# A change to a kernel

A Trainium2 kernel in Tile. Each change is traced through the code before it is run; then its result is given, and at the end why.

## The inputs

From the reference program:

~~~python
D_MODEL = 1024
BATCH = 1
SEQ = 128
DEPTH = 1
DEC_BATCH = 1
DEC_SEQ = 2048
PAST_LEN = 128
GRID_W = 64
D_MIX = D_MODEL
D_CONV = D_MIX // 2
D_MLSTM = D_MIX - D_CONV
N_HEADS = 4
HEAD_DIM = D_MLSTM // N_HEADS
N_GATES = 4 * N_HEADS
D_IN = 3 * D_CONV + 4 * D_MLSTM + N_GATES
D_FF = ((8 * D_MODEL // 3 + 127) // 128) * 128
CHUNK = 128
EPS = 1e-6
kernel_name = 'hymba_conv_mlstm_diffusion_step'
_drawn_inputs = setup_inputs
def setup_inputs(seed: int = 0) -> dict:
    key = jax.random.key(seed)
    ks = jax.random.split(key, 24)
    nrm = lambda k, shape, scale: scale * jax.random.normal(k, shape, jnp.float32)
    forget_bias = jnp.linspace(3.0, 6.0, N_HEADS)
    gate_offset = jnp.zeros((4, N_HEADS), jnp.float32).at[1].set(forget_bias).at[3].set(forget_bias)
    return {
        'x_prompt': nrm(ks[0], (BATCH, SEQ, D_MODEL), 1.0),
        'x_sample': nrm(ks[1], (DEC_BATCH, DEC_SEQ, D_MODEL), 1.0),
        'state_C': nrm(ks[2], (DEC_BATCH, DEPTH, 2, N_HEADS, HEAD_DIM, HEAD_DIM), 0.5),
        'state_n': nrm(ks[3], (DEC_BATCH, DEPTH, 2, N_HEADS, HEAD_DIM), 0.5),
        'state_m': nrm(ks[4], (DEC_BATCH, DEPTH, 2, N_HEADS), 1.0),
        'c': nrm(ks[5], (DEC_BATCH, D_MODEL), 1.0),
        'c_ctx': nrm(ks[6], (D_MODEL,), 1.0),
        'w_mod': nrm(ks[7], (DEPTH, D_MODEL, 6 * D_MODEL), D_MODEL ** -0.5),
        'b_mod': nrm(ks[8], (DEPTH, 6 * D_MODEL), 0.02),
        'norm1': 1.0 + nrm(ks[9], (DEPTH, D_MODEL), 0.02),
        'w_in': nrm(ks[10], (DEPTH, D_MODEL, D_IN), D_MODEL ** -0.5),
        'b_gate': gate_offset + nrm(ks[11], (DEPTH, 4, N_HEADS), 0.1),
        'conv_sc_w': nrm(ks[12], (DEPTH, 3, D_CONV), 3 ** -0.5),
        'conv_sc_b': nrm(ks[13], (DEPTH, D_CONV), 0.02),
        'mh_norm': 1.0 + nrm(ks[14], (DEPTH, D_MLSTM), 0.02),
        'w_out': nrm(ks[15], (DEPTH, D_MIX, D_MODEL), D_MIX ** -0.5),
        'norm2': 1.0 + nrm(ks[16], (DEPTH, D_MODEL), 0.02),
        'w_up': nrm(ks[17], (DEPTH, D_MODEL, 2 * D_FF), D_MODEL ** -0.5),
        'conv_ffn_w': nrm(ks[18], (DEPTH, 3, 2 * D_FF), 3 ** -0.5),
        'conv_ffn_b': nrm(ks[19], (DEPTH, 2 * D_FF), 0.02),
        'w_down': nrm(ks[20], (DEPTH, D_FF, D_MODEL), D_FF ** -0.5),
        'final_norm': 1.0 + nrm(ks[21], (D_MODEL,), 0.02),
    }
def setup_inputs(seed=0):
    import zlib
    import numpy as np
    out = dict(_drawn_inputs(seed))
    spreads = {}
    factors = {'state_C': 8.0,
     'state_n': 8.0,
     'state_m': 8.0,
     'conv_sc_b': 6.361,
     'mh_norm': 8.0,
     'norm2': 5.013,
     'conv_ffn_b': 6.142,
     'final_norm': 2.752}
    for name, (base, spread) in spreads.items():
        noise = np.random.default_rng([zlib.crc32(name.encode()), seed]).standard_normal(out[name].shape)
        drawn = base * np.exp(spread * noise) if base else spread * noise
        out[name] = __import__('jax').numpy.asarray(drawn.astype(out[name].dtype))
    for name, factor in factors.items():
        out[name] = (out[name] * factor).astype(out[name].dtype)
    return out
~~~

## The kernel

This version passes the check below. Parts that the changes do not touch are left out, as marked.

~~~python
from contextlib import ExitStack
from itertools import chain, islice
import numpy as np
import concourse.bass as bass
import concourse.tile as tile
from concourse import mybir
from concourse._compat import with_exitstack
F32 = mybir.dt.float32
F32R = mybir.dt.float32r
AF = mybir.ActivationFunctionType
ALU = mybir.AluOpType
AX = mybir.AxisListType
PSUM = bass.MemoryType.PSUM
DRAM = bass.MemoryType.DRAM
P = 128
D = 1024
KT = 8
NCH = 17
T = NCH * P
NL = 16
H = 4
GW = 64
FT = 22
EPS = 1e-6
QS = 128 ** -0.5
NEG = -1.0e30
WN = 1056
BL = [(i, min(384, T - i)) for i in range(0, T, 384)]
BA = (0, 1, 2)
BB = (3, 4, 5)
def bc(ap, shape):
    return ap.to_broadcast(shape)
def chunks(b):
    t0, n = BL[b]
    return range(t0 // P, (t0 + n) // P)
def spans(t0, t1):
    return [(a, b, v) for a, b, v in ((t0, min(t1, P), 0), (max(t0, P), t1, 1)) if a < b]
@with_exitstack
def hymba_kernel(ctx: ExitStack, tc: tile.TileContext, I, O):
    nc = tc.nc
    V, S, G, PE, Q = nc.vector, nc.scalar, nc.gpsimd, nc.tensor, nc.sync
    dr = ctx.enter_context(tc.tile_pool(name="dr", bufs=1, space=DRAM))
    cst = ctx.enter_context(tc.tile_pool(name="cst", bufs=1))
    hp_ = ctx.enter_context(tc.tile_pool(name="hp", bufs=3))
    wp = ctx.enter_context(tc.tile_pool(name="wp", bufs=4))
    xp = ctx.enter_context(tc.tile_pool(name="xp", bufs=2))
    pa = ctx.enter_context(tc.tile_pool(name="pa", bufs=4, space=PSUM))
    pst = ctx.enter_context(tc.tile_pool(name="pst", bufs=1, space=PSUM))
    kD = dr.tile([H, P, T], F32, name="kD")
    qD = dr.tile([H, P, T], F32, name="qD")
    oD = dr.tile([H, P, T], F32, name="oD")
    vD = dr.tile([NCH, P, H, 129], F32, name="vD")
    sD = dr.tile([2, NL, P, 2, 2, 129], F32, name="sD")
    nD = dr.tile([NCH * H, 2, 2, P], F32, name="nD")
    yD = dr.tile([KT, P, T], F32, name="yD")
    xD = dr.tile([KT, P, T], F32, name="xD")
    eD = dr.tile([2 * FT, P, P], F32, name="eD")
    def const(name, src, shape, pool=cst):
        t = pool.tile(shape, F32, name=name)
        Q.dma_start(t, src)
        return t
    cs = const("cs", I["cc"], [P, KT, 2])
    ident = cst.tile([P, P], F32, name="ident")
    ones = cst.tile([P, P], F32, name="ones")
    V.memset(ones, 1.0)
    mhalf = cst.tile([P, 4], F32, name="mhalf")
    V.memset(mhalf, -0.5)
    csil = cst.tile([P, KT, 2], F32, name="csil")
    S.activation(csil, cs, AF.Silu)
    modT = cst.tile([P, 48, 2], F32, name="modT")
    ab = cst.tile([P, 2, KT, 2], F32, name="ab")
    rc = cst.tile([P, NCH], F32, name="rc")
    bmod = cst.tile([P, 48], F32, name="bmod")
    nrm = cst.tile([P, 3, KT], F32, name="nrm")
    def load_w(src, n=1024):
        st = wp.tile([P, WN], F32, name="wst", bufs=2)
        Q.dma_start(st[:, :n], src)
        wh = wp.tile([P, WN], F32R, name="wh")
        S.activation(wh[:, :n], st[:, :n], AF.Copy)
        wl = wp.tile([P, WN], F32R, name="wl")
        for a in (0, n // 2):
            G.tensor_sub(wl[:, a:a + n // 2], st[:, a:a + n // 2], wh[:, a:a + n // 2].bitcast(F32))
        return wh, wl
    def affine(n, k0, k1):
        s0 = 8 if n == 0 else 32
        V.scalar_tensor_tensor(ab[:, n, k0:k1], modT[:, s0 + k0:s0 + k1, :], 1.0,
                               bc(nrm[:, n, k0:k1, None], [P, k1 - k0, 2]), op0=ALU.add, op1=ALU.mult)
    def inv_rms(ss, n, r):
        nch = (n + P - 1) // P
        ps = pst.tile([P, 512], F32, name="st")
        for i in range(nch):
            w = min(P, n - i * P)
            PE.matmul(ps[:w, i:i + 1], ss[:, i * P:i * P + w], ones[:, 0:1], start=True, stop=True)
        for i0, i1, w in ((0, n // P, P), (n // P, nch, n % P)):
            if i0 < i1 and w:
                V.tensor_scalar(r[:w, i0:i1], ps[:w, i0:i1], 1.0 / D, EPS, op0=ALU.mult, op1=ALU.add)
                G.tensor_tensor(r[:w, i0:i1], r[:w, i0:i1], mhalf[:w, i0:i1], op=ALU.pow)
    def spread(r, n):
        ps = pst.tile([P, 512], F32, name="st")
        for i in range((n + P - 1) // P):
            w = min(P, n - i * P)
            PE.matmul(ps[:, i * P:i * P + w], bc(r[:w, i:i + 1], [w, P]), ident[:w, :w], start=True, stop=True)
        return ps
    def load_x(b, src, pool, name, bufs):
        t0, n = BL[b]
        xt = []
        for kh in range(2):
            x = pool.tile([P, 4, 384], F32, name=name, bufs=bufs)
            Q.dma_start(x[:, :, :n], src[4 * kh:4 * kh + 4, :, t0:t0 + n].rearrange("k p t -> p k t"))
            xt.append(x)
        return xt
    def rcol(b):
        t0, n = BL[b]
        return rc[:, t0 // P:(t0 + n) // P]
    def squares(b, xt):
        n = BL[b][1]
        ss = sqp.tile([P, 384], F32, name="ss")
        for k in range(KT):
            x = xt[k // 4][:, k % 4, :n]
            if k == 0:
                S.activation(ss[:, :n], x, AF.Square)
                continue
            sq = sqp.tile([P, 384], F32, name="sq")
            S.activation(sq[:, :n], x, AF.Square)
            V.tensor_add(ss[:, :n], ss[:, :n], sq[:, :n])
        return ss
    def apply(b, xt, norm):
        t0, n = BL[b]
        rb = spread(rcol(b), n)
        hH = hp_.tile([P, KT, 384], F32R, name="hH")
        hL = hp_.tile([P, KT, 384], F32R, name="hL")
        sh = 0 if norm == 0 else 24
        for k in range(KT):
            x = xt[k // 4][:, k % 4]
            for a, e, v in spans(t0, t0 + n):
                a, e = a - t0, e - t0
                V.scalar_tensor_tensor(x[:, a:e], x[:, a:e], ab[:, norm, k, v:v + 1], rb[:, a:e],
                                       op0=ALU.mult, op1=ALU.mult)
                sv = modT[:, sh + k, v:v + 1]
                if k % 2 == 0:
                    S.activation(hH[:, k, a:e], x[:, a:e], AF.Identity, bias=sv)
                    V.scalar_tensor_tensor(hL[:, k, a:e], x[:, a:e], sv, hH[:, k, a:e].bitcast(F32),
                                           op0=ALU.add, op1=ALU.subtract)
                else:
                    S.activation(x[:, a:e], x[:, a:e], AF.Identity, bias=sv)
                    S.activation(hH[:, k, a:e], x[:, a:e], AF.Copy)
                    G.tensor_sub(hL[:, k, a:e], x[:, a:e], hH[:, k, a:e].bitcast(F32))
        return hH, hL
    def make_h(b, src, norm):
        return apply(b, load_x(b, src, xp, "xt", 2), norm)
    def gemm(w, h, n):
        (wh, wl), (hH, hL) = w, h
        acc = pa.tile([P, 512], F32, name="acc")
        for k in range(KT):
            w_h, w_l = wh[:, k * P:(k + 1) * P], wl[:, k * P:(k + 1) * P]
            PE.matmul(acc[:, :n], w_h, hH[:, k, :n], start=(k == 0), stop=False)
            PE.matmul(acc[:, :n], w_h, hL[:, k, :n], start=False, stop=False)
            PE.matmul(acc[:, :n], w_l, hH[:, k, :n], start=False, stop=(k == KT - 1))
        return acc
    with ExitStack() as ph1:
        sqp = ph1.enter_context(tc.tile_pool(name="sqp", bufs=2))
        rp = ph1.enter_context(tc.tile_pool(name="rp", bufs=4))
        gp = ph1.enter_context(tc.tile_pool(name="gp", bufs=1))
        pm = ph1.enter_context(tc.tile_pool(name="pm", bufs=1, space=PSUM))
        maskN = gp.tile([P, 2, P], F32, name="maskN")
        bgate = gp.tile([P, 16], F32, name="bgate")
        scw = gp.tile([P, 4, 4], F32, name="scw")
        mhn = gp.tile([P, 4], F32, name="mhn")
        gates = gp.tile([P, NCH, 16], F32, name="gates")
        def load_vg(j):
            return [load_w(I["w_vg"][j, kk], WN) for kk in range(2)]
        def vg(blocks, hs, ws):
            for b in blocks:
                hH, hL = hs[b]
                for j in range(2):
                    for c in chunks(b):
                        o = c * P - BL[b][0]
                        acc = pa.tile([P, 512], F32, name="acc")
                        for k in range(KT):
                            w_h, w_l = (x[:, (k % 4) * 264:(k % 4 + 1) * 264] for x in ws[2 * j + k // 4])
                            a_h, a_l = hH[:, k, o:o + P], hL[:, k, o:o + P]
                            PE.matmul(acc[:, :264], a_h, w_h, start=(k == 0), stop=False)
                            PE.matmul(acc[:, :264], a_h, w_l, start=False, stop=False)
                            PE.matmul(acc[:, :264], a_l, w_h, start=False, stop=(k == KT - 1))
                        r = rp.tile([P, 2, 129], F32, name="rv")
                        G.memset(r[:, :, 128:129], 1.0)
                        S.activation(r[:, :, :P], acc[:, :256].rearrange("p (h d) -> p h d", h=2), AF.Copy)
                        Q.dma_start(vD[c][:, 2 * j:2 * j + 2], r)
                        V.tensor_add(gates[:, c, j * 8:(j + 1) * 8], acc[:, 256:264],
                                     bgate[:, j * 8:(j + 1) * 8])
                        yield
        def head(w, b, h, hs, dst, func, scale):
            t0, n = BL[b]
            acc = gemm(w, hs[b], n)
            r = rp.tile([P, 384], F32, name="row")
            S.activation(r[:, :n], acc[:, :n], func, scale=scale)
            Q.dma_start(dst[h][:, t0:t0 + n], r[:, :n])
        def heads(blocks, hs, w0, dst, func, scale, by_block=False):
            if by_block:
                ws = [load_w(I["w_in"][w0 + h]) for h in range(H)]
# ... lines 201 to 210 left out
        def shortconv(blocks, hs):
            for m in range(4):
                wc, wx, wb = (load_w(I["w_in"][o + m]) for o in (4, 8, 0))
                for b in blocks:
                    t0, n = BL[b]
                    acc = gemm(wc, hs[b], n)
                    cr = rp.tile([P, 384], F32, name="cr", bufs=2)
# ... lines 218 to 221 left out
                    yr = rp.tile([P, 384], F32, name="yr", bufs=2)
# ... lines 223 to 236 left out
        def out_proj(grps):
            for grp in grps:
                ys, sss = [], []
                for b in grp:
                    t0, n = BL[b]
                    yH = hp_.tile([P, KT, 384], F32R, name="hH")
                    yL = hp_.tile([P, KT, 384], F32R, name="hL")
                    for kh in range(2):
                        yt = xp.tile([P, 4, 384], F32, name="xt")
                        Q.dma_start(yt[:, :, :n], yD[4 * kh:4 * kh + 4, :, t0:t0 + n].rearrange("k p t -> p k t"))
                        for k in range(4):
                            S.activation(yH[:, 4 * kh + k, :n], yt[:, k, :n], AF.Copy)
                            V.tensor_sub(yL[:, 4 * kh + k, :n], yt[:, k, :n], yH[:, 4 * kh + k, :n].bitcast(F32))
                    ys.append((yH, yL))
                    sss.append(sqp.tile([P, 384], F32, name="ss"))
                for m in range(KT):
                    w = load_w(I["w_out"][m])
                    for b, y, ss in zip(grp, ys, sss):
                        t0, n = BL[b]
                        xr = rp.tile([P, 384], F32, name="row")
                        Q.dma_start(xr[:, :n], I["x"][m][:, t0:t0 + n])
                        acc = gemm(w, y, n)
                        for a, e, v in spans(t0, t0 + n):
# ... lines 260 to 265 left out
                        else:
                            sq = sqp.tile([P, 384], F32, name="sq")
# ... lines 268 to 270 left out
                for b, ss in zip(grp, sss):
                    inv_rms(ss, BL[b][1], rcol(b))
        def run(g, side=None, every=1):
            for i, _ in enumerate(g):
                if side and i % every == 0:
                    next(side, None)
        hs = {}
        with tc.tile_pool(name="start", bufs=1) as stp:
            def mod_pe(mt):
                st = stp.tile([P, 1024], F32, name="wm", bufs=5)
                Q.dma_start(st, I["w_mod"][mt])
                ps = pa.tile([P, 512], F32, name="acc")
                for k in range(KT):
                    PE.matmul(ps[:, :P], st[:, k * P:(k + 1) * P], bc(csil[:, k, None, :], [P, 64, 2]),
                              start=(k == 0), stop=(k == KT - 1))
                V.tensor_scalar(modT[:, mt, :], ps[:, :2], bmod[:, mt:mt + 1], None, op0=ALU.add)
            def mods(k0, k1):
                for k in range(k0, k1):
                    mod_pe(8 + k)
                    mod_pe(k)
                    affine(0, k, k + 1)
            Q.dma_start(bmod, I["b_mod"])
            Q.dma_start(nrm, I["norms"])
            Q.dma_start(ident, I["ident"])
            ws = load_vg(0)
            mods(0, 2)
            xs = {3: load_x(3, I["x"], xp, "xt", 2)}
            ss = squares(3, xs[3])
            mods(2, 5)
            inv_rms(ss, 384, rcol(3))
            mods(5, 8)
            hs[3] = apply(3, xs[3], 0)
            ws += load_vg(1)
            Q.dma_start(bgate, I["b_gate"].to_broadcast([P, 16]))
            Q.dma_start(scw, I["conv_sc_w"])
            Q.dma_start(mhn, I["mh_norm"])
            Q.dma_start(maskN, I["maskN"])
            cB = stp.tile([P, 2, 1024], F32, name="cB")
            Q.dma_start(cB.rearrange("p v f -> p (v f)"), I["cr"].to_broadcast([P, 2048]))
            S.activation(cB, cB, AF.Silu)
            def mod_dve():
                for mt in range(16, 48):
                    st = stp.tile([P, 1024], F32, name="wm", bufs=5)
                    Q.dma_start(st, I["w_modr"][mt - 16])
                    t = stp.tile([P, 2], F32, name="mt", bufs=2)
                    for v in range(2):
                        jk = pm.tile([P, 2, 512], F32, name="y")
                        V.scalar_tensor_tensor(jk.rearrange("p a b -> p (a b)"), st, 1.0, cB[:, v], op0=ALU.mult, op1=ALU.mult,
                                               accum_out=t[:, v:v + 1])
                    V.tensor_scalar(modT[:, mt, :], t, bmod[:, mt:mt + 1], None, op0=ALU.add)
                    if mt == 39:
                        affine(1, 0, KT)
                    yield
            def prep(b):
                xs[b] = load_x(b, I["x"], stp, "xs", 4)
                ss = squares(b, xs[b])
                yield
                inv_rms(ss, BL[b][1], rcol(b))
                yield
                hs[b] = apply(b, xs[b], 0)
                yield
            def first_stats():
                for b in BA:
                    ss = squares(b, load_x(b, I["x"], xp, "xt", 2))
                    yield
                    inv_rms(ss, BL[b][1], rcol(b))
                    yield
            side = chain(first_stats(), mod_dve())
            run(vg((3,), hs, ws), prep(4), 2)
            run(vg((4,), hs, ws), prep(5), 2)
            run(vg((5,), hs, ws))
            run(heads(BB, hs, 16, kD, AF.Copy, 1.0), side, 2)
            run(heads(BB, hs, 12, qD, AF.Copy, QS), side, 2)
            run(shortconv(BB, hs), side)
            run(side)
# ... lines 346 to 349 left out
        ml = ph1.enter_context(tc.tile_pool(name="ml", bufs=1))
        WG, EM, AC = range(3)
        def row_scans(ls, ir, groups, m_in, dst):
            b = gt.tile([P, P], F32, name="rb")
            a = gt.tile([P, P], F32, name="ra")
            am = gt.tile([P, P], F32, name="rm")
            e = gt.tile([P, 2], F32, name="re")
# ... lines 357 to 367 left out
            dec = gt.tile([P, 2], F32, name="rd")
            nl = gt.tile([P, 2], F32, name="rl")
# ... lines 370 to 374 left out
            o = gt.tile([P, 3, P], F32, name="ro")
            wi = gt.tile([P, P], F32, name="rw")
# ... lines 377 to 388 left out
        def gate_phase():
            ic = gt.tile([P, 136], F32, name="ic")
            fc = gt.tile([P, 136], F32, name="fc")
# ... lines 392 to 396 left out
            e = gt.tile([P, 136], F32, name="fe")
# ... lines 398 to 402 left out
            ls = gt.tile([P, P], F32, name="ls")
            ir = gt.tile([P, P], F32, name="ir")
            for t, o in ((fc, ls), (ic, ir)):
                ps = pm.tile([P, 512], F32, name="S")
                PE.transpose(ps[:, :P], t[:, :P], ident)
                V.tensor_copy(o, ps[:, :P])
            sm0 = gt.tile([1, 8], F32, name="sm0")
            Q.dma_start(sm0, I["state_m"])
            def lat_m(e):
                yield
                ps = pm.tile([P, 512], F32, name="S")
                for i in range(2):
                    PE.matmul(ps[0:1, i * P:(i + 1) * P], e[:, i:i + 1], ident, start=True, stop=True)
                er = gt.tile([1, 2, 2, NL, H], F32, name="er")
                V.tensor_copy(er.rearrange("o a d c h -> o (a d c h)"), ps[0:1, :256])
                mi = gt.tile([1, 2, NL, H], F32, name="mi")
# ... lines 419 to 429 left out
                ps = pm.tile([P, 512], F32, name="S")
                PE.matmul(ps[:, 0:1], mi.rearrange("o d c h -> o (d c h)"), ones[0:1, 0:1],
                          start=True, stop=True)
                mc = gt.tile([P, 1], F32, name="mc")
# ... lines 434 to 437 left out
            cols = ml.tile([P, 3, P], F32, name="cols")
            ps = pm.tile([P, 512], F32, name="S")
# ... lines 440 to 442 left out
            ps = pm.tile([P, 512], F32, name="S")
            PE.matmul(ps[:, :P], bc(dec[:, 0:1], [P, P]), ident, start=True, stop=True)
            decB = ml.tile([P, P], F32, name="decB")
            V.tensor_copy(decB, ps[:, :P])
            ls2 = gt.tile([64, P], F32, name="ls2")
            ir2 = gt.tile([64, P], F32, name="ir2")
            zc = gt.tile([P, 1], F32, name="zc")
            V.memset(zc, 0.0)
            def ctx_m(e):
                return zc
                yield
            for t, oo in ((fc, ls2), (ic, ir2)):
                ps = pm.tile([P, 512], F32, name="S")
                for d in range(2):
                    PE.matmul(ps[32 * d:32 * d + 4, d * P:(d + 1) * P], t[:, 128 + 4 * d:132 + 4 * d],
                              ident, start=True, stop=True)
                for d in range(2):
                    V.tensor_copy(oo[32 * d:32 * d + 4], ps[32 * d:32 * d + 4, d * P:(d + 1) * P])
            o2, _, nl2 = yield from row_scans(ls2, ir2, [(0, 4), (32, 36)], ctx_m, nD[:H])
            yield
            colc = ml.tile([P, 3, 8], F32, name="colc")
            for d in range(2):
                ps = pm.tile([P, 2, 512], F32, name="y")
                Q.dma_start(O["m"][d, :, None], nl2[32 * d:32 * d + 4, 1:2])
                for i in range(3):
                    PE.matmul(ps[:, d, 4 * i:4 * i + 4], o2[32 * d:32 * d + 4, i],
                              ident[32 * d:32 * d + 4, 32 * d:32 * d + 4], start=True, stop=True)
                V.tensor_copy(colc[:, :, 4 * d:4 * d + 4], ps[:, d, :12].rearrange("p (i h) -> p i h", h=4))
            return cols, colc, decB
        def colsel(cols, kind, c, hp):
            a = cols[:, kind].rearrange("p (d r) -> p d r", d=2)
            return a[:, :, c * 4 + 2 * hp:c * 4 + 2 * hp + 2].rearrange("p d h -> p h d")
        def load2(pool, name, src, c, hp):
            t = pool.tile([P, 2, P], F32, name=name, bufs=3)
            Q.dma_start(t, src[2 * hp:2 * hp + 2, :, c * P:(c + 1) * P].rearrange("h p t -> p h t"))
            return t
        def load_v(c, hp):
            v2 = ml.tile([P, 2, 129], F32, name="v2", bufs=4)
            Q.dma_start(v2, vD[c][:, 2 * hp:2 * hp + 2])
            return v2
        class Sums:
            def __init__(self, c, hp):
                self.c, self.hp = c, hp
            def load(self):
                self.k2, self.v2 = load2(ml, "k2", kD, self.c + 1, self.hp), load_v(self.c + 1, self.hp)
            def first(self):
                c, hp = self.c, self.hp
                wg = colsel(colc if c < 0 else cols, WG, max(c, 0), hp)
                ps = pm.tile([P, 512], F32, name="S")
                for h in range(2):
                    PE.transpose(ps[:, h * P:(h + 1) * P], self.k2[:, h], ident)
                self.kT = ml.tile([P, 256], F32, name="kT", bufs=2)
                S.activation(self.kT, ps[:, :256], AF.Copy)
                self.vw = ml.tile([P, 2, 2, 129], F32, name="vw", bufs=2)
                V.tensor_tensor(self.vw, bc(self.v2[:, :, None, :], [P, 2, 2, 129]),
                                bc(wg[:, :, :, None], [P, 2, 2, 129]), op=ALU.mult)
            def second(self):
                c, hp = self.c, self.hp
                pk = pm.tile([P, 2, 512], F32, name="y")
                for h in range(2):
                    PE.matmul(pk[:, h, :258], self.kT[:, h * P:(h + 1) * P],
                              self.vw[:, h].rearrange("p d n -> p (d n)"), start=True, stop=True)
                if c < 0:
                    so = ml.tile([P, 2, 2, 129], F32, name="sb", bufs=4)
                    S.activation(so.rearrange("p h d n -> p h (d n)"), pk[:, :, :258], AF.Copy)
                    Q.dma_start(O["s"][:, 2 * hp:2 * hp + 2], so)
                    return
                sb = sbs[hp]
                S.activation(sb[:, :, 0, :], pk[:, :, :129], AF.Copy)
                if c:
                    nsb = ml.tile([P, 2, 2, 129], F32, name="sb", bufs=4)
                    for h in range(2):
                        r = 64 + c * 4 + 2 * hp + h
                        V.scalar_tensor_tensor(nsb[:, h, 1, :], sb[:, h, 1, :], decB[:, r:r + 1],
                                               pk[:, h, 129:258], op0=ALU.mult, op1=ALU.add)
                    sbs[hp] = nsb
                Q.dma_start(sD[hp, c], sb)
            def third(self):
                pass
        class Mix:
            def __init__(self, c, hp):
                self.c, self.hp = c, hp
                self.cols = colc if c < 0 else cols
            def load(self):
                c, hp = self.c, self.hp
                self.k2, self.v2 = load2(ml, "k2", kD, c + 1, hp), load_v(c + 1, hp)
                self.q2 = load2(mb, "q2", qD, c + 1, hp)
                self.R = mb.tile([P, 2, 2, 2, P], F32, name="R", bufs=3)
                r0 = (c + 1) * H + 2 * hp
                Q.dma_start(self.R.rearrange("p h k d t -> p (h k d t)"),
                            nD[r0:r0 + 2].rearrange("h k d t -> (h k d t)")[None, :].to_broadcast([P, 1024]))
                if c >= 0:
                    self.sb = ml.tile([P, 2, 2, 129], F32, name="sb", bufs=4)
                    Q.dma_start(self.sb, sD[hp, c])
            def first(self):
                c, hp, R = self.c, self.hp, self.R
                W = R[:, :, 0]
                psS = pm.tile([P, 512], F32, name="S")
# ... lines 541 to 547 left out
                if c >= 0:
                    self.qs = mb.tile([P, 2, 2, P], F32, name="qs", bufs=2)
                    V.tensor_tensor(self.qs, R[:, :, 1], bc(self.q2[:, :, None, :], [P, 2, 2, P]), op=ALU.mult)
                V.tensor_tensor(W, bc(psS[:, :256].rearrange("p (h t) -> p h t", h=2)[:, :, None, :],
                                      [P, 2, 2, P]), W, op=ALU.mult)
            def second(self):
                c, hp, sf = self.c, self.hp, sfs[self.hp]
                self.o2 = load2(mb, "o2", oD, c + 1, hp)
                y = pm.tile([P, 2, 512], F32, name="y")
                for h in range(2):
                    for d in range(2):
                        o = y[:, h, d * 129:(d + 1) * 129]
                        if c >= 0:
                            PE.matmul(o, self.qs[:, h, d], sf[:, h] if d == 0 else self.sb[:, h, 1],
                                      start=True, stop=False)
                        PE.matmul(o, self.R[:, h, 0, d], self.v2[:, h], start=c < 0, stop=True)
                if 0 <= c < NL - 1:
                    for h in range(2):
                        r = c * 4 + 2 * hp + h
                        V.scalar_tensor_tensor(sf[:, h], sf[:, h], decB[:, r:r + 1], self.sb[:, h, 0],
                                               op0=ALU.mult, op1=ALU.add)
                yv = y[:, :, :258].rearrange("p h (d n) -> p h d n", d=2)
                den = mb.tile([P, 2, 2], F32, name="den", bufs=2)
                V.tensor_tensor(den, yv[:, :, :, 128], colsel(self.cols, EM, max(c, 0), hp), op=ALU.max)
                V.scalar_tensor_tensor(den, yv[:, :, :, 128], -1.0, den, op0=ALU.mult, op1=ALU.max)
                V.reciprocal(den, den)
                hv = self.hv = mb.tile([P, 2, P], F32, name="hv", bufs=3)
                ss = mb.tile([P, 2], F32, name="hss", bufs=2)
                sj = mb.tile([P, P], F32, name="sj", bufs=2)
                for h in range(2):
                    S.activation(hv[:, h], yv[:, h, 0, :P], AF.Copy, scale=den[:, h, 0:1])
                    V.scalar_tensor_tensor(hv[:, h], yv[:, h, 1, :P], den[:, h, 1:2], hv[:, h],
                                           op0=ALU.mult, op1=ALU.add)
                    S.activation(sj, hv[:, h], AF.Square, accum_out=ss[:, h:h + 1])
                V.tensor_scalar(ss, ss, 1.0 / P, EPS, op0=ALU.mult, op1=ALU.add)
                G.tensor_tensor(ss, ss, mhalf[:, :2], op=ALU.pow)
                for h in range(2):
                    S.activation(hv[:, h], hv[:, h], AF.Copy, scale=ss[:, h:h + 1])
            def third(self):
                c, hp, o2 = self.c, self.hp, self.o2
                psT = pst.tile([P, 512], F32, name="st")
                for h in range(2):
                    PE.transpose(psT[:, h * P:(h + 1) * P], self.hv[:, h], ident)
                for h in range(2):
                    V.scalar_tensor_tensor(o2[:, h], psT[:, h * P:(h + 1) * P], mhn[:, 2 * hp + h:2 * hp + h + 1], o2[:, h],
                                           op0=ALU.mult, op1=ALU.mult)
                t0 = (c + 1) * P
                Q.dma_start(yD[4 + 2 * hp:6 + 2 * hp, :, t0:t0 + P].rearrange("h d t -> d h t"), o2)
# ... lines 596 to 610 left out
        with tc.tile_pool(name="gt", bufs=1) as gt:
# ... lines 612 to 622 left out
        mb = ph1.enter_context(tc.tile_pool(name="mb", bufs=1))
        sbs, sfs = [], []
        for hp in range(2):
            sb = ml.tile([P, 2, 2, 129], F32, name="sb", bufs=4)
            Q.dma_start(sb[:, :, 1, :], I["state"][:, 1, 2 * hp:2 * hp + 2, :])
            sbs.append(sb)
            sf = mb.tile([P, 2, 129], F32, name=f"sf{hp}")
# ... lines 630 to 636 left out
        last = out_proj(((4, 5),))
# ... lines 638 to 641 left out
    NU = 1088
    with ExitStack() as ph3:
        ff = ph3.enter_context(tc.tile_pool(name="ff", bufs=2))
        pd = ph3.enter_context(tc.tile_pool(name="pd", bufs=3, space=PSUM))
        class Half:
            def __init__(self, hf):
                self.hf, self.blocks, self.g0 = hf, (BA, BB)[hf], hf * NU
                self.hs, self.xa = {}, None
            def load_xa(self):
                self.xa = ff.tile([P, KT, NU], F32, name="xa", bufs=1)
                for m in range(KT):
                    Q.dma_start(self.xa[:, m], xD[m][:, self.g0:self.g0 + NU])
            def up(self, mts):
                ws = [load_w(I["w_up"][mt]) for mt in mts]
                raws = [ff.tile([P, 1152], F32, name="raw") for mt in mts]
# ... lines 657 to 672 left out
            def conv(self, mt, raw):
                t = ff.tile([P, NU], F32, name="tt")
# ... lines 675 to 677 left out
                def tap(o, i, w):
                    V.scalar_tensor_tensor(o, i, w, o, op0=ALU.mult, op1=ALU.add)
# ... lines 680 to 688 left out
            def raws(self, j):
                if j:
                    return [self.up((mt,))[0] for mt in (j, FT + j)]
                return self.up((j, FT + j))
            def glu(self, j, raws=None):
                ta, tg = (self.conv(mt, raw) for mt, raw in zip((j, FT + j), raws or self.raws(j)))
                S.activation(tg, tg, AF.Silu)
                V.tensor_mul(ta, ta, tg)
                uH = ff.tile([P, NU], F32R, name="uH", bufs=3)
                uL = ff.tile([P, NU], F32R, name="uL", bufs=3)
                S.activation(uH, ta, AF.Copy)
                V.tensor_sub(uL, ta, uH.bitcast(F32))
                return uH, uL
            def down(self, js, us, last=False):
                xa, g0 = self.xa, self.g0
                ws = [load_w(I["w_down"][j]) for j in js]
                end = len(js) - 1
                fins = []
                def finish(o, n, fin):
                    r = xp.tile([P, 4], F32, name="fr")
                    V.tensor_add(fin[:, 2, :n], fin[:, 2, :n], fin[:, 3, :n])
                    inv_rms(fin[:, 2], n, r)
                    rb = spread(r, n)
                    for m in range(KT):
                        V.scalar_tensor_tensor(xa[:, m, o:o + n], xa[:, m, o:o + n], nrm[:, 2, m:m + 1],
                                               rb[:, :n], op0=ALU.mult, op1=ALU.mult)
                        Q.dma_start(O["y"][m][:, g0 + o:g0 + o + n], xa[:, m, o:o + n])
                for o, n in ((0, 384), (384, 352), (736, 352)):
                    fin = xp.tile([P, 4, 384], F32, name="xt") if last else None
                    for m in range(KT):
                        acc = pd.tile([P, 512], F32, name="dn")
                        mm = slice(m * P, (m + 1) * P)
                        for i, ((wh, wl), (uH, uL)) in enumerate(zip(ws, us)):
                            PE.matmul(acc[:, :n], wh[:, mm], uH[:, o:o + n], start=(i == 0), stop=False)
                            PE.matmul(acc[:, :n], wh[:, mm], uL[:, o:o + n], start=False, stop=False)
                            PE.matmul(acc[:, :n], wl[:, mm], uH[:, o:o + n], start=False, stop=(i == end))
                        for a, e, v in spans(g0 + o, g0 + o + n):
                            a, e = a - g0, e - g0
                            gate = modT[:, 40 + m, v:v + 1]
                            if self.hf and end == 0 and m % 2:
                                tmp = xp.tile([P, 4, 384], F32, name="xt")[:, 0, :e - a]
                                S.activation(tmp, acc[:, a - o:e - o], AF.Copy, scale=gate)
                                G.tensor_add(xa[:, m, a:e], xa[:, m, a:e], tmp)
                            else:
                                V.scalar_tensor_tensor(xa[:, m, a:e], acc[:, a - o:e - o], gate, xa[:, m, a:e],
                                                       op0=ALU.mult, op1=ALU.add)
                        if last:
                            p = m % 2
                            q = fin[:, p + 2 if m < 2 else p, :n]
                            S.activation(q, xa[:, m, o:o + n], AF.Square)
                            if m > 1:
                                (G if p else V).tensor_add(fin[:, p + 2, :n], fin[:, p + 2, :n], q)
                    if last:
                        if fins:
                            finish(*fins.pop())
                        fins.append((o, n, fin))
                if last:
                    finish(*fins.pop())
        def halves(h0):
            due = None
            for hf in range(2):
                t = Half(hf)
                t.hs[t.blocks[0]] = h0
                u = [t.glu(0)]
                if due:
                    due()
                t.load_xa()
                t.down((0,), u)
                for j in range(1, 19, 2):
                    u = [t.glu(j), t.glu(j + 1)]
                    t.down((j, j + 1), u)
                u = [t.glu(19), t.glu(20)]
                r = t.raws(21)
                if hf:
                    u.append(t.glu(21, r))
                    t.down((19,), u[:1])
                else:
                    t.down((19,), u[:1])
                    h0 = make_h(BB[0], xD, 1)
                    u.append(t.glu(21, r))
                due = lambda t=t, u=u: t.down((20, 21), u[1:], last=True)
            due()
        halves(h0)
_SHAPES = {"y": (KT, P, T), "s": (P, H, 2, 129), "m": (2, H)}
def _layout(x_prompt, x_sample, state_C, state_n, state_m, c, c_ctx, w_mod, b_mod, norm1, w_in, b_gate,
            conv_sc_w, conv_sc_b, mh_norm, w_out, norm2, w_up, conv_ffn_w, conv_ffn_b, w_down, final_norm):
    def tiles(w):
        n = w.shape[1] // P
        return w.reshape(KT, P, n, P).transpose(2, 1, 0, 3).reshape(n, P, KT * P)
    def cols(*a):
        return np.stack([v.reshape(-1, P).T for v in a], -1)
    w = w_in[0]
# ... lines 781 to 808 left out
def kernel(**inputs):
# ... lines 810 to 814 left out
    ins = {k[3:]: nc.dram_tensor(k, a.shape, mybir.dt.from_np(a.dtype), kind="ExternalInput").ap()
           for k, a in arrays.items()}
    outs = {k: nc.dram_tensor(f"out_{k}", s, F32, kind="ExternalOutput").ap() for k, s in _SHAPES.items()}
# ... lines 818 to 830 left out
~~~

## The check

Each version is built for the chip and then run in the instruction-level simulator with its race detector on. The run must end, and the outputs must be finite and agree with the reference within bounds. A version can fail by a data race, a semaphore race, a deadlock, NaN or inf, wrong values, a read of memory that it has not written, or a refusal by the build. The simulator fills memory that was never written with NaN and refuses most reads of bytes that still belong to an earlier tile. Tile gives a tile its slot at its first write; tiles of one tag take their slots in the order in which the code first writes them, while other ready work may be reordered; a deadlock over slots is found when the kernel is built. The race detector takes semaphore waits and drains, with what follows from them, as order. Queue order serves between TensorE's matmuls and transposes, except in the row-tile case below; on another engine it does not order a compute instruction's write after an earlier compute instruction's read, whatever the distance. It also counts as data races, when nothing orders them, two engines on one PSUM bank and 32-partition quadrant, reads included; two matmuls from different row tiles of one tiling mode into one bank and quadrant; and two Pool instructions in which different Q7 cores both read or both write the same 16 partitions, the cores being counted from each operand's start partition. A wait on an engine's compute instruction covers its earlier compute instructions. Most reads of SBUF or PSUM bytes last written under another tensor's name are refused, padding included.

## Change 1, to the kernel above

~~~diff
--- before.py
+++ after.py
@@ -104,9 +104,9 @@
     def load_x(b, src, pool, name, bufs):
         t0, n = BL[b]
         xt = []
-        for kh in range(2):
-            x = pool.tile([P, 4, 384], F32, name=name, bufs=bufs)
-            Q.dma_start(x[:, :, :n], src[4 * kh:4 * kh + 4, :, t0:t0 + n].rearrange("k p t -> p k t"))
+        for k in range(0, KT, 2):
+            x = pool.tile([P, 2, 384], F32, name=name, bufs=bufs)
+            Q.dma_start(x[:, :, :n], src[k:k + 2, :, t0:t0 + n].rearrange("k p t -> p k t"))
             xt.append(x)
         return xt
     def rcol(b):
@@ -116,7 +116,7 @@
         n = BL[b][1]
         ss = sqp.tile([P, 384], F32, name="ss")
         for k in range(KT):
-            x = xt[k // 4][:, k % 4, :n]
+            x = xt[k // 2][:, k % 2, :n]
             if k == 0:
                 S.activation(ss[:, :n], x, AF.Square)
                 continue
@@ -131,7 +131,7 @@
         hL = hp_.tile([P, KT, 384], F32R, name="hL")
         sh = 0 if norm == 0 else 24
         for k in range(KT):
-            x = xt[k // 4][:, k % 4]
+            x = xt[k // 2][:, k % 2]
             for a, e, v in spans(t0, t0 + n):
                 a, e = a - t0, e - t0
                 V.scalar_tensor_tensor(x[:, a:e], x[:, a:e], ab[:, norm, k, v:v + 1], rb[:, a:e],
@@ -147,7 +147,7 @@
                     G.tensor_sub(hL[:, k, a:e], x[:, a:e], hH[:, k, a:e].bitcast(F32))
         return hH, hL
     def make_h(b, src, norm):
-        return apply(b, load_x(b, src, xp, "xt", 2), norm)
+        return apply(b, load_x(b, src, xp, "xt", 4), norm)
     def gemm(w, h, n):
         (wh, wl), (hH, hL) = w, h
         acc = pa.tile([P, 512], F32, name="acc")
@@ -241,12 +241,11 @@
                     t0, n = BL[b]
                     yH = hp_.tile([P, KT, 384], F32R, name="hH")
                     yL = hp_.tile([P, KT, 384], F32R, name="hL")
-                    for kh in range(2):
-                        yt = xp.tile([P, 4, 384], F32, name="xt")
-                        Q.dma_start(yt[:, :, :n], yD[4 * kh:4 * kh + 4, :, t0:t0 + n].rearrange("k p t -> p k t"))
-                        for k in range(4):
-                            S.activation(yH[:, 4 * kh + k, :n], yt[:, k, :n], AF.Copy)
-                            V.tensor_sub(yL[:, 4 * kh + k, :n], yt[:, k, :n], yH[:, 4 * kh + k, :n].bitcast(F32))
+                    yt = load_x(b, yD, xp, "xt", 4)
+                    for k in range(KT):
+                        y = yt[k // 2][:, k % 2, :n]
+                        S.activation(yH[:, k, :n], y, AF.Copy)
+                        V.tensor_sub(yL[:, k, :n], y, yH[:, k, :n].bitcast(F32))
                     ys.append((yH, yL))
                     sss.append(sqp.tile([P, 384], F32, name="ss"))
                 for m in range(KT):
@@ -277,7 +276,7 @@
         hs = {}
         with tc.tile_pool(name="start", bufs=1) as stp:
             def mod_pe(mt):
-                st = stp.tile([P, 1024], F32, name="wm", bufs=5)
+                st = stp.tile([P, 1024], F32, name="wm", bufs=4)
                 Q.dma_start(st, I["w_mod"][mt])
                 ps = pa.tile([P, 512], F32, name="acc")
                 for k in range(KT):
@@ -289,40 +288,44 @@
                     mod_pe(8 + k)
                     mod_pe(k)
                     affine(0, k, k + 1)
+            mod_pe(8)
             Q.dma_start(bmod, I["b_mod"])
             Q.dma_start(nrm, I["norms"])
+            mod_pe(0)
+            affine(0, 0, 1)
             Q.dma_start(ident, I["ident"])
+            mods(1, 2)
+            xs = {3: load_x(3, I["x"], xp, "xt", 4)}
+            ss = squares(3, xs[3])
+            mods(2, 4)
             ws = load_vg(0)
-            mods(0, 2)
-            xs = {3: load_x(3, I["x"], xp, "xt", 2)}
-            ss = squares(3, xs[3])
-            mods(2, 5)
             inv_rms(ss, 384, rcol(3))
-            mods(5, 8)
+            mods(4, 8)
             hs[3] = apply(3, xs[3], 0)
             ws += load_vg(1)
             Q.dma_start(bgate, I["b_gate"].to_broadcast([P, 16]))
-            Q.dma_start(scw, I["conv_sc_w"])
-            Q.dma_start(mhn, I["mh_norm"])
-            Q.dma_start(maskN, I["maskN"])
             cB = stp.tile([P, 2, 1024], F32, name="cB")
-            Q.dma_start(cB.rearrange("p v f -> p (v f)"), I["cr"].to_broadcast([P, 2048]))
-            S.activation(cB, cB, AF.Silu)
+            def late():
+                Q.dma_start(scw, I["conv_sc_w"])
+                Q.dma_start(mhn, I["mh_norm"])
+                Q.dma_start(maskN, I["maskN"])
+                Q.dma_start(cB.rearrange("p v f -> p (v f)"), I["cr"].to_broadcast([P, 2048]))
+                S.activation(cB, cB, AF.Silu)
             def mod_dve():
                 for mt in range(16, 48):
-                    st = stp.tile([P, 1024], F32, name="wm", bufs=5)
+                    st = stp.tile([P, 1024], F32, name="wm", bufs=4)
                     Q.dma_start(st, I["w_modr"][mt - 16])
                     t = stp.tile([P, 2], F32, name="mt", bufs=2)
                     for v in range(2):
-                        jk = pm.tile([P, 2, 512], F32, name="y")
-                        V.scalar_tensor_tensor(jk.rearrange("p a b -> p (a b)"), st, 1.0, cB[:, v], op0=ALU.mult, op1=ALU.mult,
+                        jk = stp.tile([P, 1024], F32, name="jk")
+                        V.scalar_tensor_tensor(jk, st, 1.0, cB[:, v], op0=ALU.mult, op1=ALU.mult,
                                                accum_out=t[:, v:v + 1])
                     V.tensor_scalar(modT[:, mt, :], t, bmod[:, mt:mt + 1], None, op0=ALU.add)
                     if mt == 39:
                         affine(1, 0, KT)
                     yield
             def prep(b):
-                xs[b] = load_x(b, I["x"], stp, "xs", 4)
+                xs[b] = load_x(b, I["x"], stp, "xs", 8)
                 ss = squares(b, xs[b])
                 yield
                 inv_rms(ss, BL[b][1], rcol(b))
@@ -331,10 +334,11 @@
                 yield
             def first_stats():
                 for b in BA:
-                    ss = squares(b, load_x(b, I["x"], xp, "xt", 2))
+                    ss = squares(b, load_x(b, I["x"], xp, "xt", 4))
                     yield
                     inv_rms(ss, BL[b][1], rcol(b))
                     yield
+            late()
             side = chain(first_stats(), mod_dve())
             run(vg((3,), hs, ws), prep(4), 2)
             run(vg((4,), hs, ws), prep(5), 2)
@@ -462,12 +466,12 @@
             yield
             colc = ml.tile([P, 3, 8], F32, name="colc")
             for d in range(2):
-                ps = pm.tile([P, 2, 512], F32, name="y")
+                ps = pm.tile([P, 512], F32, name=f"y{d}")
                 Q.dma_start(O["m"][d, :, None], nl2[32 * d:32 * d + 4, 1:2])
                 for i in range(3):
-                    PE.matmul(ps[:, d, 4 * i:4 * i + 4], o2[32 * d:32 * d + 4, i],
+                    PE.matmul(ps[:, 4 * i:4 * i + 4], o2[32 * d:32 * d + 4, i],
                               ident[32 * d:32 * d + 4, 32 * d:32 * d + 4], start=True, stop=True)
-                V.tensor_copy(colc[:, :, 4 * d:4 * d + 4], ps[:, d, :12].rearrange("p (i h) -> p i h", h=4))
+                V.tensor_copy(colc[:, :, 4 * d:4 * d + 4], ps[:, :12].rearrange("p (i h) -> p i h", h=4))
             return cols, colc, decB
         def colsel(cols, kind, c, hp):
             a = cols[:, kind].rearrange("p (d r) -> p d r", d=2)
@@ -498,23 +502,25 @@
                                 bc(wg[:, :, :, None], [P, 2, 2, 129]), op=ALU.mult)
             def second(self):
                 c, hp = self.c, self.hp
-                pk = pm.tile([P, 2, 512], F32, name="y")
-                for h in range(2):
-                    PE.matmul(pk[:, h, :258], self.kT[:, h * P:(h + 1) * P],
+                pk = [pm.tile([P, 512], F32, name=f"y{h}") for h in range(2)]
+                for h in range(2):
+                    PE.matmul(pk[h][:, :258], self.kT[:, h * P:(h + 1) * P],
                               self.vw[:, h].rearrange("p d n -> p (d n)"), start=True, stop=True)
                 if c < 0:
                     so = ml.tile([P, 2, 2, 129], F32, name="sb", bufs=4)
-                    S.activation(so.rearrange("p h d n -> p h (d n)"), pk[:, :, :258], AF.Copy)
+                    for h in range(2):
+                        S.activation(so[:, h].rearrange("p d n -> p (d n)"), pk[h][:, :258], AF.Copy)
                     Q.dma_start(O["s"][:, 2 * hp:2 * hp + 2], so)
                     return
                 sb = sbs[hp]
-                S.activation(sb[:, :, 0, :], pk[:, :, :129], AF.Copy)
+                for h in range(2):
+                    S.activation(sb[:, h, 0, :], pk[h][:, :129], AF.Copy)
                 if c:
                     nsb = ml.tile([P, 2, 2, 129], F32, name="sb", bufs=4)
                     for h in range(2):
                         r = 64 + c * 4 + 2 * hp + h
                         V.scalar_tensor_tensor(nsb[:, h, 1, :], sb[:, h, 1, :], decB[:, r:r + 1],
-                                               pk[:, h, 129:258], op0=ALU.mult, op1=ALU.add)
+                                               pk[h][:, 129:258], op0=ALU.mult, op1=ALU.add)
                     sbs[hp] = nsb
                 Q.dma_start(sD[hp, c], sb)
             def third(self):
@@ -553,10 +559,10 @@
             def second(self):
                 c, hp, sf = self.c, self.hp, sfs[self.hp]
                 self.o2 = load2(mb, "o2", oD, c + 1, hp)
-                y = pm.tile([P, 2, 512], F32, name="y")
+                ys = [pm.tile([P, 512], F32, name=f"y{h}") for h in range(2)]
                 for h in range(2):
                     for d in range(2):
-                        o = y[:, h, d * 129:(d + 1) * 129]
+                        o = ys[h][:, d * 129:(d + 1) * 129]
                         if c >= 0:
                             PE.matmul(o, self.qs[:, h, d], sf[:, h] if d == 0 else self.sb[:, h, 1],
                                       start=True, stop=False)
@@ -566,18 +572,18 @@
                         r = c * 4 + 2 * hp + h
                         V.scalar_tensor_tensor(sf[:, h], sf[:, h], decB[:, r:r + 1], self.sb[:, h, 0],
                                                op0=ALU.mult, op1=ALU.add)
-                yv = y[:, :, :258].rearrange("p h (d n) -> p h d n", d=2)
-                den = mb.tile([P, 2, 2], F32, name="den", bufs=2)
-                V.tensor_tensor(den, yv[:, :, :, 128], colsel(self.cols, EM, max(c, 0), hp), op=ALU.max)
-                V.scalar_tensor_tensor(den, yv[:, :, :, 128], -1.0, den, op0=ALU.mult, op1=ALU.max)
-                V.reciprocal(den, den)
+                em = colsel(self.cols, EM, max(c, 0), hp)
                 hv = self.hv = mb.tile([P, 2, P], F32, name="hv", bufs=3)
                 ss = mb.tile([P, 2], F32, name="hss", bufs=2)
                 sj = mb.tile([P, P], F32, name="sj", bufs=2)
                 for h in range(2):
-                    S.activation(hv[:, h], yv[:, h, 0, :P], AF.Copy, scale=den[:, h, 0:1])
-                    V.scalar_tensor_tensor(hv[:, h], yv[:, h, 1, :P], den[:, h, 1:2], hv[:, h],
-                                           op0=ALU.mult, op1=ALU.add)
+                    y = ys[h][:, :258].rearrange("p (d n) -> p d n", d=2)
+                    den = mb.tile([P, 2], F32, name="den", bufs=4)
+                    V.tensor_tensor(den, y[:, :, 128], em[:, h], op=ALU.max)
+                    V.scalar_tensor_tensor(den, y[:, :, 128], -1.0, den, op0=ALU.mult, op1=ALU.max)
+                    V.reciprocal(den, den)
+                    S.activation(hv[:, h], y[:, 0, :P], AF.Copy, scale=den[:, 0:1])
+                    V.scalar_tensor_tensor(hv[:, h], y[:, 1, :P], den[:, 1:2], hv[:, h], op0=ALU.mult, op1=ALU.add)
                     S.activation(sj, hv[:, h], AF.Square, accum_out=ss[:, h:h + 1])
                 V.tensor_scalar(ss, ss, 1.0 / P, EPS, op0=ALU.mult, op1=ALU.add)
                 G.tensor_tensor(ss, ss, mhalf[:, :2], op=ALU.pow)
@@ -704,17 +710,23 @@
                 ws = [load_w(I["w_down"][j]) for j in js]
                 end = len(js) - 1
                 fins = []
-                def finish(o, n, fin):
+                def finish(o, n, sums):
                     r = xp.tile([P, 4], F32, name="fr")
-                    V.tensor_add(fin[:, 2, :n], fin[:, 2, :n], fin[:, 3, :n])
-                    inv_rms(fin[:, 2], n, r)
+                    V.tensor_add(sums[:, 0, :n], sums[:, 0, :n], sums[:, 1, :n])
+                    inv_rms(sums[:, 0], n, r)
                     rb = spread(r, n)
-                    for m in range(KT):
-                        V.scalar_tensor_tensor(xa[:, m, o:o + n], xa[:, m, o:o + n], nrm[:, 2, m:m + 1],
-                                               rb[:, :n], op0=ALU.mult, op1=ALU.mult)
-                        Q.dma_start(O["y"][m][:, g0 + o:g0 + o + n], xa[:, m, o:o + n])
-                for o, n in ((0, 384), (384, 352), (736, 352)):
-                    fin = xp.tile([P, 4, 384], F32, name="xt") if last else None
+                    S.activation(sums[:, 1, :n], rb[:, :n], AF.Copy)
+                    for m in (5, 6, 0, 1, 7, 2, 3, 4):
+                        x = xa[:, m, o:o + n]
+                        if m < 5:
+                            V.scalar_tensor_tensor(x, x, nrm[:, 2, m:m + 1], rb[:, :n], op0=ALU.mult, op1=ALU.mult)
+                        else:
+                            S.activation(x, x, AF.Copy, scale=nrm[:, 2, m:m + 1])
+                            G.tensor_mul(x, x, sums[:, 1, :n])
+                        Q.dma_start(O["y"][m][:, g0 + o:g0 + o + n], x)
+                for o, n in ((0, 384), (384, 384), (768, 320)):
+                    if last:
+                        sums, tmps = (xp.tile([P, 2, 384], F32, name="xt", bufs=4) for _ in range(2))
                     for m in range(KT):
                         acc = pd.tile([P, 512], F32, name="dn")
                         mm = slice(m * P, (m + 1) * P)
@@ -726,7 +738,7 @@
                             a, e = a - g0, e - g0
                             gate = modT[:, 40 + m, v:v + 1]
                             if self.hf and end == 0 and m % 2:
-                                tmp = xp.tile([P, 4, 384], F32, name="xt")[:, 0, :e - a]
+                                tmp = xp.tile([P, 2, 384], F32, name="xt", bufs=4)[:, 0, :e - a]
                                 S.activation(tmp, acc[:, a - o:e - o], AF.Copy, scale=gate)
                                 G.tensor_add(xa[:, m, a:e], xa[:, m, a:e], tmp)
                             else:
@@ -734,14 +746,14 @@
                                                        op0=ALU.mult, op1=ALU.add)
                         if last:
                             p = m % 2
-                            q = fin[:, p + 2 if m < 2 else p, :n]
+                            q = (sums if m < 2 else tmps)[:, p, :n]
                             S.activation(q, xa[:, m, o:o + n], AF.Square)
                             if m > 1:
-                                (G if p else V).tensor_add(fin[:, p + 2, :n], fin[:, p + 2, :n], q)
+                                (G if p else V).tensor_add(sums[:, p, :n], sums[:, p, :n], q)
                     if last:
                         if fins:
                             finish(*fins.pop())
-                        fins.append((o, n, fin))
+                        fins.append((o, n, sums))
                 if last:
                     finish(*fins.pop())
         def halves(h0):
~~~

### Trace

1. Hunks in diff order.
   - `load_x`: four `[P, 2, 384]` tiles instead of two `[P, 4, 384]`.
   - `squares`, `apply`: index `xt[k // 2][:, k % 2]`. `make_h`: `bufs` 4.
   - `out_proj`: input through `load_x`, tag `xt`.
   - `mod_pe`: tag `wm` 5 to 4 slots.
   - Start sequence: `mod_pe(8)` and `mod_pe(0)` moved around the loads of `bmod`, `nrm`, `ident`; `load_vg(0)` later; `late()` holds the `scw`, `mhn`, `maskN`, `cB` loads.
   - `mod_dve`: junk output goes from PSUM `y` to SBUF `jk`.
   - `prep`, `first_stats`: slot counts 8 and 4.
   - `colc`, `Sums.second`, `Mix.second`: the two-bank `y` becomes `y0` and `y1`; `den` is per head.
   - `down`: `sums` and `tmps` replace `fin`; spans become 384, 384, 320; `finish` splits its products over V, S and G.

2. `load_x` arithmetic. For k = 0, 2, 4, 6 the source is `src[k:k + 2]`, so k = 5 is found at `xt[2][:, 1]`, which holds row 4 + 1. k = 0 gives `xt[0][:, 0]` and k = 7 gives `xt[3][:, 1]`. Bytes of `xt`: 4 slots of 2·384·4 = 3072 are 12288, against 2 of 6144 before. `xs`: 8 × 3072 = 24576, equal to 4 × 6144. Each block takes four slots, and blocks 4 and 5 together fill the eight of `xs`. The mapping closes.

3. Could `xt` run out of slots during the first block? Block 3 takes all four until `apply(3)`; the printed code between touches `wm`, `acc` and `st` only, and `first_stats` starts later. In `out_proj`, each block's four tiles are read by the copies and subtractions before the next block's loads are needed. No cycle appears.

4. Start sequence, first trip. The new order is:
   `mod_pe(8)`
   `Q.dma_start(bmod, I["b_mod"])`
   `Q.dma_start(nrm, I["norms"])`
   `mod_pe(0)`
   `affine(0, 0, 1)`
   What does `mod_pe(8)` read? It loads `wm` and runs eight matmuls over `csil`, which the early Silu wrote. It ends with `V.tensor_scalar(modT[:, mt, :], ps[:, :2], bmod[:, mt:mt + 1], None, op0=ALU.add)`, so it reads `bmod[:, 8:9]`.

5. Who writes `bmod` before that? Its creation is `bmod = cst.tile([P, 48], F32, name="bmod")`, which writes nothing. Unlike `cs`, it is not made through `const`, which would load it. The only printed write is `Q.dma_start(bmod, I["b_mod"])`, which now comes after the whole body of `mod_pe(8)`. No omitted segment lies between the tile's creation and this call.
   Could scheduling put the load first anyway? Dependencies follow the order in which the code writes the instructions: the read comes first, so the later DMA is a write after that read, and nothing makes the read wait for it. The tile also takes its slot at its first write, so at this read there is no earlier write under the name `bmod`. In the old order, `mods(0, 2)` followed the load. This suspicion stays open as a fault: the first modulation column adds memory that was never written. `modT[:, 8]` would then feed `affine(0, 0, 1)` and every row of k = 0.

6. The neighbours of that call: `mod_pe(0)` reads `bmod[:, 0:1]` after its load, and `affine(0, 0, 1)` reads `nrm` after its load. `ident` is loaded before the first `spread`. `mods(1, 2)`, `mods(2, 4)` and `mods(4, 8)` complete k = 1 to 7, and `ab` is complete before `apply(3)`. Only the call for mt = 8 stands ahead of its operand.

7. `late()` runs before `side` is consumed: `cB` is written by DMA and Silu before `mod_dve`, and `scw`, `mhn`, `maskN` before their users. `load_vg(0)` and `load_vg(1)` fill the four `wh` and `wl` slots ahead of `vg`. `jk` takes 4096 bytes in `start`, exactly what the removed `wm` slot gave back. It is written by V alone and never read; its slot reuse follows Tile's release. `st` and `cB` both start at partition 0, so the mixed-quadrant hazard for two SBUF inputs does not arise.

8. PSUM banks in phase 1: `pa` 4, `st` 1, `S` 1, `y0` and `y1` 2, which is 8. The Trainium skill's PSUM page gives eight banks per partition, and one matmul output fits one bank; 258 fp32 columns fit. Left-out lines could name another `pm` tag, but none is visible. In `colc`, the matmuls of d = 0 and d = 1 come from row tiles 0 and 32 and land in `y0` and `y1`, so the row tiles do not share a bank.

9. `Mix.second`: `em` is `[P, 2, 2]` in h, d order, so `em[:, h]` is `[P, 2]`, matching `y[:, :, 128]`. Each V instruction has at most one PSUM tensor input. ScalarE and VectorE accesses of one bank are serialized by Tile. `Sums.second` copies the same columns 0–128 and 129–257 as before.

10. `down`: spans 0–384, 384–768, 768–1088 cover 1088. For n = 320, `inv_rms` uses w = 128, 128, 64 and fills `r[:64, 2:3]`; `spread` reads exactly those 64 rows. `sums` rows 0 and 1 are written at m = 0 and 1 before any addition. Two blocks hold at most four `xt` slots, and the first pair's `tmps` slot is free before block three. In `finish`, `sums[:, 1]` is rewritten only after V's addition read it, and G reads SBUF only. The order m = 5, 6, 0, 1, 7, 2, 3, 4 visits all eight rows.

11. Weighing: slots, banks and indices close in the printed lines. The fault of step 5 holds on every schedule and is met at the very first modulation tile: `mod_pe(8)` reads `bmod[:, 8:9]` before the load that writes it. NaN in later results would only be its consequence. The forecast is failure by a read of never-written memory.

Verdict before the run: it reads memory that it has not written, or goes out of bounds (chance of passing: 3 in 100).

### Result

The version read memory that it had not written, or went out of bounds.

~~~text
RuntimeError: Attempt to read data for sbuf tensor bmod_96 (id: 14) accessed memory that's uninitialized
~~~

## Trying a fix

Step 5 found it: `bmod_96` is the SBUF tile `bmod`, whose column `bmod[:, 8:9]` is read by `mod_pe(8)` ahead of the load that writes it. A repair must put that load first; `nrm` is not read before `affine(0, 0, 1)` and may stay where the change put it.

~~~diff
--- before.py
+++ after.py
@@ -289,6 +289,6 @@
                     mod_pe(k)
                     affine(0, k, k + 1)
+            Q.dma_start(bmod, I["b_mod"])
             mod_pe(8)
-            Q.dma_start(bmod, I["b_mod"])
             Q.dma_start(nrm, I["norms"])
             mod_pe(0)
~~~

With the load written first, each `V.tensor_scalar` on `modT` depends on it, and no other printed start line reads ahead of its writer: `nrm` and `ident` are still loaded in time. The swap adds no tile, slot or byte. What remains is a second fault that the early stop hid, in the split banks `y0` and `y1`, the four `xt` slots or the new `finish`; steps 8 to 10 closed these, so a pass is likely. Chance of passing: 88 in 100.

The patched version passed the check.

The run confirms that the early read of `bmod` stopped the version and that no second fault hid behind it in the simulator; the patched version was not run on a chip. The patch cures the fault, since the closing `V.tensor_scalar` of each `mod_pe` now depends on the load. It gives up only the queue place of the first `w_mod` load ahead of `bmod`. Loading `bmod` where its tile is made would also serve.

## Why change 1 failed

The rule that decides comes from the code's trace order and the check: a write traced after a read cannot supply that read, and most reads of memory not yet written are refused, the read of `bmod[:, 8:9]` by `V.tensor_scalar` among them. In the kernel before the change, `Q.dma_start(bmod, I["b_mod"])` stood ahead of `mods(0, 2)` and so protected the same `mod_pe` body.

A chip would be harmed too (not run): by the code nothing puts the bias in place before the read. `modT[:, 8]` would be the matmul result plus whatever SBUF held, and through `affine(0, 0, 1)` it would scale the whole k = 0 part of the normalised input.

The trace in hindsight. Steps 4 and 5 decided it.

Step 3 is false in "touches `wm`, `acc` and `st` only". Between `load_x(3, ...)` and `apply(3, ...)` the code also writes `ss` and `sq` in `squares`, `wst`, `wh` and `wl` in `load_vg(0)`, `modT` and `ab` in `mods`, and `rc` in `inv_rms`. None of these is an `xt` tile, so its conclusion holds.

Step 5 is false in "No omitted segment lies between": left-out lines inside `heads`, `shortconv` and `out_proj` stand between the tile's creation and the call. The message shows that they do not fill `bmod` in time.

Step 6 is false in "`ab` is complete before `apply(3)`": only `ab[:, 0]` is, since `ab[:, 1]` is written by `affine(1, 0, KT)` in `mod_dve`, which runs later. `apply(3, xs[3], 0)` reads only `ab[:, 0]`, so its conclusion holds.

Step 9 is false in that `Sums.second` "copies" columns 129–257: it copies them only for c < 0, and for c > 0 `V.scalar_tensor_tensor` adds them to the scaled state. The columns read are the same as before, so its conclusion holds.

Step 8's bank total rests partly on left-out lines; the patched version's build and pass support it.

To carry over. When a start sequence is reordered so that a helper runs earlier, list every tile that the helper reads, down to its last instruction, and check that the write which fills each one is traced before the helper's read of it.
